# A change to a kernel

A Trainium2 kernel in raw Bass. Each change is traced through the code before it is run; then its result is given, and at the end why.

## The inputs

From the reference program:

~~~python
D_MODEL = 1024
BATCH = 1
SEQ = 512
DEPTH = 4
N_MIXERS = 3
N_MLA_LAYERS = (DEPTH + 2) // 3
N_SWA_LAYERS = (DEPTH + 1) // 3
N_FOX_LAYERS = DEPTH // 3
BLOCK = 128
NEG_INF = -1e30
RMS_EPS = 1e-6
LN_EPS = 1e-5
DEEPNORM_ALPHA = (2 * DEPTH) ** 0.25
DEEPNORM_BETA = (8 * DEPTH) ** -0.25
MLA_HEADS = 16
MLA_NOPE_DIM = 64
MLA_ROPE_DIM = 32
MLA_V_DIM = 64
MLA_Q_RANK = 384
MLA_KV_RANK = 256
ROPE_THETA = 10000.0
MLA_WIDTH = MLA_HEADS * MLA_V_DIM
MLA_IN = MLA_Q_RANK + MLA_KV_RANK + MLA_ROPE_DIM + MLA_WIDTH
SWA_Q_HEADS = 16
SWA_KV_HEADS = 4
SWA_GROUP = SWA_Q_HEADS // SWA_KV_HEADS
SWA_HEAD_DIM = 64
WINDOW = 128
SWA_WIDTH = SWA_Q_HEADS * SWA_HEAD_DIM
SWA_KV_WIDTH = SWA_KV_HEADS * SWA_HEAD_DIM
SWA_IN = 2 * SWA_WIDTH + 2 * SWA_KV_WIDTH
FOX_HEADS = 16
FOX_HEAD_DIM = 64
FOX_WIDTH = FOX_HEADS * FOX_HEAD_DIM
FOX_IN = 4 * FOX_WIDTH + FOX_HEADS
DEPTH_2 = 1
HEAD_DIM = 64
MIX_WIDTH = D_MODEL
GROUP_WIDTH = MIX_WIDTH // 4
CONV_WIDTH = 3
IDX_HEADS = 8
def setup_inputs(seed=0):
    out = dict(first_inputs(seed))
    for name, value in second_inputs(seed + 1).items():
        if name != "x":
            out[name + "_2"] = value
    return out
def setup_inputs(seed=0):
    import zlib
    import numpy as np
    out = dict(_drawn_inputs(seed))
    spreads = {}
    factors = {'mla_q_norm': 8.0, 'mla_kv_norm': 8.0, 'swa_sinks': 7.72, 'g_ple_2': 23.548}
    for name, (base, spread) in spreads.items():
        noise = np.random.default_rng([zlib.crc32(name.encode()), seed]).standard_normal(out[name].shape)
        drawn = base * np.exp(spread * noise) if base else spread * noise
        out[name] = jnp.asarray(drawn.astype(out[name].dtype))
    for name, factor in factors.items():
        out[name] = (out[name] * factor).astype(out[name].dtype)
    return out
~~~

## The kernel

This version passes the check below. Parts that the changes do not touch are left out, as marked.

~~~python
from contextlib import ExitStack
import numpy as np
import concourse.bass as bass
from concourse import mybir
F32 = mybir.dt.float32
F32R = mybir.dt.float32r
I32 = mybir.dt.int32
ALU = mybir.AluOpType
ACT = mybir.ActivationFunctionType
P = 128
S = 512
T = S // P
D = 1024
# ... lines 14 to 21 left out
HEADS = 16
# ... lines 23 to 31 left out
TOPK = min(256, S // 4)
# ... lines 33 to 37 left out
RING = 4
RAW = 3
LEAD = 3
UNIT = 1024
CAUSAL_KEYS = [128, 256, 384, 512]
WINDOW_KEYS = [128, 256, 256, 256]
VF_PARTS = [(0, 3), (3, 6), (6, 8)]
FOX_VALUES = {-1: 1, 2: 2, 5: 3}
OUT_ORDER = (0, 1, 2, 3, 6, 7, 4, 5)
# ... lines 47 to 52 stand in the diff
    units = []
    def tile(name, src, c0, n=P):
        units.append((name, KD, n, [(None, 0, n, reads(src, c0, c0 + n))], 0))
    def values(src, c0):
        for half in range(2):
            units.append(("v", KD // 2, 256, [(None, 0, 256, reads(src[half * 512:(half + 1) * 512, :], c0, c0 + 256))], 0))
# ... lines 59 to 61 left out
    def mla(j):
# ... lines 63 to 71 left out
        def rope(g):
            units.append(("q_rope", QR // P, P, [(None, ROPE * n, ROPE, reads(wq, (4 * g + h) * QH + HD, (4 * g + h + 1) * QH))
                                                 for n, h in enumerate((0, 2, 1, 3))], 0))
# ... lines 75 to 156 left out
    for lo, hi in ((0, KF_A), (KF_A, KF)):
# ... lines 158 to 162 left out
    rows("ple_proj", w["w_ple_proj_2"][0], 2)
    return units
def build(nc, w, consts, out):
    units = plan_units(w)
    ctx = ExitStack()
    with ctx:
        def sb(name, shape, dt=F32):
            return ctx.enter_context(nc.sbuf_tensor(name, shape, dt))
        def sem(name):
            return ctx.enter_context(nc.semaphore(name))
        XTh, XTl = sb("XTh", [P, KD, S], F32R), sb("XTl", [P, KD, S], F32R)
        OTh, OTl = sb("OTh", [P, KD, S], F32R), sb("OTl", [P, KD, S], F32R)
        QKh, QKl = sb("QKh", [P, 8, S], F32R), sb("QKl", [P, 8, S], F32R)
        AB = sb("AB", [P, 8192])
        x_tok = AB[:, 0:T * D].rearrange("p (t n) -> p t n", t=T)
        V = sb("V", [P, T, 256])
        VV = [V, sb("V_odd", [P, T, 256])]
        G = sb("G", [P, 8, S])
        PB = AB[:, T * D:8192]
        misc = sb("misc", [P, 1152])
        w_raw = sb("w_raw", [P, RAW, UNIT])
        w_hi, w_lo = sb("w_hi", [P, RING, UNIT], F32R), sb("w_lo", [P, RING, UNIT], F32R)
        ident = sb("ident", [P, P])
        swap_halves = sb("swap_halves", [P, P])
        zmask = sb("zmask", [P, S])
        ones = sb("ones", [P, P])
        otmp = sb("otmp", [P, S])
        mx, nb, rs, es, ri = (sb(n, [P, 2, 8]) for n in ("mx", "nb", "rs", "es", "ri"))
        sink, nsink = sb("sink", [P, HEADS]), sb("nsink", [P, HEADS])
# ... lines 192 to 207 left out
        banks = ctx.enter_context(nc.psum_tensor("banks", [P, 8, S], F32))
        bank = [banks[:, i, :] for i in range(8)]
# ... lines 210 to 217 left out
        YT = PB[:, 2048:3072]
        HT = [YT, PB[:, 3072:4096]]
        SBP = [[AB[:, 2560 + 2560 * b + 1280 * x:2560 + 2560 * b + 1280 * (x + 1)] for x in range(2)] for b in range(2)]
        PTP = [AB[:, 1280 * x:1280 * (x + 1)] for x in range(2)]
        raw_in = [sem(f"raw_in{i}") for i in range(RAW)]
        fixed = sem("fixed")
        hi_done = sem("hi_done")
        lo_done = sem("lo_done")
# ... lines 226 to 237 left out
        y_done = sem("y_done")
# ... lines 239 to 244 left out
        xt_hi, xt_lo = sem("xt_hi"), sem("xt_lo")
        x_in = [sem(f"x_in{t}") for t in range(T)]
        cst, pool_cst = sem("cst"), sem("pool_cst")
        vec_in = [sem(f"vec_in{i}") for i in range(6)]
        rope_in = [sem(f"rope_in{j}") for j in range(2)]
# ... lines 250 to 258 stand in the diff
        sq_done = sem("sq_done")
        c_tmp, c_hi, c_lo = sem("c_tmp"), sem("c_hi"), sem("c_lo")
        kr_done = sem("kr_done")
        rope_done = sem("rope_done")
        pool_s1 = sem("pool_s1")
        fx, fx_m, fz_done = sem("fx"), sem("fx_m"), sem("fz_done")
        idx_s, idx_r, idx_f = sem("idx_s"), sem("idx_r"), sem("idx_f")
        pool_r, pool_d = sem("pool_r"), sem("pool_d")
        ple_sg = sem("ple_sg")
# ... lines 268 to 273 left out
        fin = sem("fin")
        out_done = sem("out_done")
# ... lines 276 to 295 left out
        slot_at, raw_at, fix_at, n_fix = [0] * RAW, [], [], 0
        for u, unit in enumerate(units):
            slot_at[u % RAW] += 16 * len(unit[3])
            raw_at.append(slot_at[u % RAW])
            n_fix += 2 * unit[4]
            fix_at.append(n_fix)
        def view(t, u, ring):
            _, nk, ncol, _, _ = units[u]
            return t[:, u % ring, 0:nk * ncol].rearrange("p (k n) -> p k n", k=nk)
# ... lines 305 to 308 left out
        class Head:
            def __init__(self, q, k, rows, vb, v, keys, scale, bias, dst, gate=None, sink=None, sel=False, packed=0):
                self.q, self.k, self.rows, self.vb, self.v, self.keys, self.scale = q, k, rows, VV[vb], v, keys, scale
                self.bias, self.dst, self.gate, self.sink, self.sel, self.p0 = bias, dst, gate, sink, sel, packed
# ... lines 313 to 320 left out
        class Pair:
# ... lines 322 to 337 left out
            def s_col(self, t):
                ts = next(ts for ts in self.s_chunks if t in ts)
                return sum(self.keys[u] for u in ts[:ts.index(t)])
# ... lines 341 to 344 left out
        def causal(h):
            return lambda t: zmask[:, S - CAUSAL_KEYS[t]:S]
        def mla_pairs():
            return [Pair(3 + i % 2, i % 3, i // 2 % 2, [(i % 2 * 2 + x) * HD for x in range(2)], CAUSAL_KEYS, MLA_SCALE,
                         lambda t, x: zmask[:, S - CAUSAL_KEYS[t]:S], (OTh, OTl, MLA_OUT[i]), gate=i,
                         rope=(QKl if i % 2 else QKh)[:, 5 + i // 2 % 2, :]) for i in range(HEADS // 2)]
# ... lines 351 to 354 left out
        def fox_pairs():
            return [Pair(i % 3, 3 + i % 3, i // 2 % 2, [(i % 2 * 2 + x) * HD for x in range(2)], CAUSAL_KEYS, SCALE,
                         lambda t, x: zmask[:, S - CAUSAL_KEYS[t]:S], (OTh, OTl, i), gate=i,
                         aug=(QKl if i // 2 % 2 else QKh, ROPE * (i % 2), i // 2)) for i in range(HEADS // 2)]
        def rel_pairs():
            return [Pair(p, 4 + p, 1 - p // 2, [(p % 2 * 2 + x) * HD for x in range(2)], CAUSAL_KEYS, SCALE,
                         lambda t, x, p=p: G[:, (2 * p + x + 4) % 8, S - CAUSAL_KEYS[t]:S],
# ... lines 362 to 364 left out
        RELU = [PB[:, S * i:S * i + S] for i in range(4)]
        IW = PB[HD:HD + IDX_HEADS, 0:S]
# ... lines 367 to 373 left out
        COS, SIN = misc[:, 0:S], misc[:, S:2 * S]
        RA, RB = AB[:, 7680:8192], G[:, 7, :]
        SQ = [PB[:, S * i:S * (i + 1)] for i in range(5)]
        DV = [AB[:, 6656:7168], AB[:, 7168:7680]]
        SG = [PB[:, 0:512], PB[:, 512:1024]]
        Y3 = V[:, :, :].rearrange("p a b -> p (a b)")
# ... lines 380 to 387 stand in the diff
        @block.tensor
        def _(pe):
            c = Count()
            def three(o, ah, al, bh, bl, first, last):
                nc.tensor.matmul(o, ah, bh, start=first, stop=False, skip_group_check=True)
                nc.tensor.matmul(o, ah, bl, start=False, stop=False, skip_group_check=True)
                return nc.tensor.matmul(o, al, bh, start=False, stop=last, skip_group_check=True)
            def unit(name):
                assert units[c.u][0] == name, (name, units[c.u][0])
                pe.wait_ge(lo_done, c.u + 1)
                h, l = view(w_hi, c.u, RING), view(w_lo, c.u, RING)
                c.u += 1
                return h, l
            def begin(n=0):
                g = c.g + n
                if g in place:
                    return bank[place[g]]
                if g >= 2:
                    pe.wait_ge(bank_free[g % 2], g // 2)
                return bank[PROJ + g % 2]
# ... lines 408 to 417 left out
            def columns(part, lo, hi, first, last):
                h, l, o, n0 = part
                nk, m = h.shape[1], h.shape[2]
                for k in range(nk):
                    mm = three(o[0:m, lo - n0:hi - n0], h[:, k, :], l[:, k, :], XTh[:, k, lo:hi], XTl[:, k, lo:hi],
# ... lines 423 to 426 left out
            def tile(name, n0=0):
# ... lines 428 to 431 left out
                else:
                    h, l = unit(name)
                    mm = columns((h, l, begin(), n0), n0, S, True, True)
# ... lines 435 to 437 left out
            def open_half(name, n0=0):
# ... lines 439 to 441 left out
                h, l = unit(name)
                part = (h, l, begin(n), n0)
                columns(part, 256, S, True, False)
# ... lines 445 to 474 left out
            def values(head=0):
                parts = [unit("v"), unit("v")]
                for half in range(2):
                    o = begin()
                    for t in (2 * half, 2 * half + 1):
                        ts = slice(t * P, (t + 1) * P)
                        for k in range(KD):
                            h, l = parts[k // 4]
                            mm = three(o[:, 256 * (t % 2):256 * (t % 2) + 256], XTh[:, k, ts], XTl[:, k, ts],
# ... lines 484 to 488 left out
            def attention(heads, between=None):
                a0 = c.head
                def scores(i):
                    hd, a = heads[i], a0 + i
                    r = slice(0, hd.rows)
# ... lines 494 to 497 left out
                    for t in (0, 2, 1, 3):
                        if t != 2 and a:
                            pe.wait_ge(s_free, 3 * (a - 1) + S_BANK[t] + 1)
                        ts = slice(t * P, (t + 1) * P)
                        ks = slice((t + 1) * P - hd.keys[t], (t + 1) * P)
                        mm = three(bank[S_BANK[t]][:, S_COL[t]:S_COL[t] + hd.keys[t]],
                                   QKh[r, hd.q, ts], QKl[r, hd.q, ts], QKh[r, hd.k, ks], QKl[r, hd.k, ks], True, True)
# ... lines 505 to 540 left out
            def pair_attention(pairs, fill, ahead):
                a0, n_pairs = c.pair, len(pairs)
                t_first = [c.tch + 2 * len(pairs[0].t_chunks) * i for i in range(n_pairs)]
                def scores(i, ch):
# ... lines 545 to 558 left out
                    for t in pr.s_chunks[ch]:
                        ts, ks, cols = at(t)
# ... lines 561 to 566 left out
                    for t in pr.s_chunks[ch]:
                        ts, ks, cols = at(t)
# ... lines 569 to 653 left out
            def row_step(k, t, src, part, first, last):
                for half in range(2):
                    ah, al = src(k, slice(t * P, (t + 1) * P))
                    hs = slice(half * S, (half + 1) * S)
                    mm = three(bank[2 * t + half][:, :], ah, al, part[0][:, 0, hs], part[1][:, 0, hs], first, last)
                return mm
# ... lines 660 to 674 left out
            def out_rows(name, n, src, first=True, last=True, turned=None, turn_at=None, chunk_at=None, early=None):
# ... lines 676 to 702 left out
                parts = []
# ... lines 704 to 706 left out
                for n_row, t in enumerate(ROWS):
                    for i in range(held):
# ... lines 709 to 713 left out
                        if i == held - 1:
                            mm.then_inc(y_done, 1)
# ... lines 716 to 735 left out
            def of(*tiles):
                return lambda k, ts: (tiles[0][:, k, ts], tiles[1][:, k, ts])
            def mla(j):
# ... lines 739 to 774 left out
                def swapped(g):
                    pe.wait_ge(swap_made, 2)
# ... lines 777 to 790 left out
                def vals(g):
                    h, l = kv[-1]
                    for half in range(2):
                        o = begin()
                        for t in (2 * half, 2 * half + 1):
                            ts = slice(t * P, (t + 1) * P)
# ... lines 797 to 835 left out
            pe.wait_ge(ident_in, 16)
# ... lines 837 to 872 left out
            def value_part(o, t, n):
                ts = slice(t * P, (t + 1) * P)
# ... lines 875 to 902 left out
            def fill(i, pos):
                if i == -2:
                    if pos == 0:
# ... lines 906 to 910 left out
                        for t in range(T):
                            mm = nc.tensor.matmul(o[0:HEADS, t * P:S], FT[:, t, :], TRI[:, 0:S - t * P], start=(t == 0),
# ... lines 913 to 926 left out
            pair_attention(fox_pairs(), fill, lambda k: out_ahead("out", of(OTh, OTl), k))
            out_rows("out", KD, of(OTh, OTl), turned=lambda t: x_tok[:, t, :], turn_at=TURNS["ln"], early=early_ln("c", "c", "c"))
# ... lines 929 to 942 left out
            def idx_block(n):
                t, h0 = 1 + n // 2, n % 2 * 4
                keys = CAUSAL_KEYS[t]
                qs = slice((t - 1) * P, t * P)
# ... lines 947 to 950 left out
                for half in range(2):
                    for p, (qp, kp) in enumerate(((QKh, QKh), (QKh, QKl), (QKl, QKh))):
                        for x in range(2):
                            r = slice(HD * x, HD * x + HD)
                            mm = nc.tensor.matmul(bank[2 * half + x][:, 0:keys], qp[r, h0 // 2 + half, qs], kp[r, 4, 0:keys],
# ... lines 956 to 983 left out
            def src(k, ts):
                return OTh[:, OUT_ORDER[k], ts], OTl[:, OUT_ORDER[k], ts]
# ... lines 986 to 991 left out
            def ple_step(k, t):
                row_step(k, t, of(XTh, XTl), ple[k], k == 0, False)
            def ple_early(turn):
                for k in range(4):
                    ple.append(unit("ple_gate"))
# ... lines 997 to 1003 left out
            for lo, hi in ((0, KF_A), (KF_A, KF)):
# ... lines 1005 to 1008 left out
                out_rows("down", hi - lo, lambda k, ts: (ff_dst[lo + k][0][:, ff_dst[lo + k][2], ts],
                                                         ff_dst[lo + k][1][:, ff_dst[lo + k][2], ts]),
# ... lines 1011 to 1024 left out
            src = of(XTh, XTl)
            for k in range(4):
                gone.append(mid(row_step(k, ROWS[3], src, ple[k], k == 0, False)))
            for k in range(4, KD - 2):
                part = unit("ple_gate")
                for t in range(T):
                    mm = row_step(k, t, src, part, False, False)
# ... lines 1032 to 1049 stand in the diff
                    project(t - 1)
            project(T - 1)
            gone.extend([(y_done, c.tile)] * 4)
        NU = len(gone)
        @block.sync
        def _(sp):
            sp.dma_start(ident[:, :], consts["ident"]).then_inc(ident_in, 16)
            def tokens(t):
                sp.dma_start(x_tok[:, t, :], w["x"][0, t * P:(t + 1) * P, :]).then_inc(x_in[t], 16)
            tokens(ROWS[0])
            tokens(ROWS[1])
            conv0 = next(u for u, x in enumerate(units) if x[0] == "conv")
            def bias_rows(h):
                for q in range(4):
                    src = scratch[h].rearrange("q l -> (q l)")[P - 1 - 32 * q:P - 1 - 32 * q + 32 * (REL_L - 1)]
                    sp.dma_start(G[32 * q:32 * q + 32, h, :], src.rearrange("(q l) -> q l", l=REL_L - 1)[:, 0:S]).then_inc(rel_in, 16)
            for u in range(NU):
                if u >= RAW:
                    sp.wait_ge(lo_done, u - RAW + 1)
# ... lines 1069 to 1071 left out
                for k, c0, n, src in units[u][3]:
                    dst = view(w_raw, u, RAW)
# ... lines 1074 to 1076 left out
                        dst = dst[:, k, c0:c0 + n]
                        if len(src.shape) == 3:
                            dst = dst.rearrange("p (h c) -> p h c", c=HD)
                    sp.dma_start(dst, src).then_inc(raw_in[u % RAW], 16)
                if u == conv0:
                    sp.wait_ge(rel_dma, 16 * 8)
# ... lines 1083 to 1092 stand in the diff
            def split(u):
                if u >= NU:
                    return
                act.wait_ge(raw_in[u % RAW], raw_at[u])
                if units[u][4]:
                    act.wait_ge(fixed, fix_at[u])
                if u >= RING:
                    act.wait_ge(*gone[u - RING])
                nc.scalar.activation(view(w_hi, u, RING), view(w_raw, u, RAW), ACT.Copy).then_inc(hi_done, 1)
            def early():
                split(c.u + LEAD)
                c.early = True
            def advance(n=1):
                for _ in range(n):
                    if not c.early:
                        split(c.u + LEAD)
                    c.early = False
                    c.u += 1
            def vectors(i, *names):
                groups_stored(act, c.g)
                for n, v in enumerate(names):
                    act.dma_start(vec[n], v.partition_broadcast(P)).then_inc(vec_in[i], 16)
            def group():
                act.wait_ge(grp, c.g + 1)
                c.g += 1
                return bank[place.get(c.g - 1, PROJ + (c.g - 1) % 2)]
# ... lines 1119 to 1123 left out
            def pair(slot):
                o = group()
                hi(QKh[0:HD, slot, :], o[0:HD, :])
                hi(QKh[0:HD, slot + 1, :], o[HD:P, :])
            def doubled(slot):
                o = group()
                for n in range(2):
                    for x in range(2):
                        hi(QKh[HD * x:HD * x + HD, slot + n, :], o[HD * n:HD * n + HD, :])
# ... lines 1133 to 1143 left out
            def gate(i):
                o = group()
                nc.scalar.activation(G[:, i, :], o[:, :], ACT.Tanh, scale=0.5).then_inc(g_hi, 1)
# ... lines 1147 to 1151 left out
            def attention(heads, between=None):
                a0 = c.head
                def exps(i):
# ... lines 1155 to 1161 left out
                    if hd.sink is not None:
                        ins = nc.scalar.activation(es[:, b, 0:4], nb[:, b, 0:4], ACT.Exp, bias=sink[:, hd.sink:hd.sink + 1])
                    ins.then_inc(exp_done, 1)
                def turned(i):
# ... lines 1166 to 1168 left out
                    for n, j in enumerate((0, 1, 2)):
                        act.wait_ge(t_done, 3 * a + n + 1)
                        width = hd.pn[j] + (P if j == 1 else 0)
                        nc.scalar.activation(PT[:, hd.pt[j]:hd.pt[j] + width], bank[PT_BANK[j]][:, 0:width], ACT.Copy)\
# ... lines 1173 to 1194 left out
            def pair_attention(pairs, fill):
                a0, n_pairs = c.pair, len(pairs)
                def exps(i, x):
# ... lines 1198 to 1206 left out
                    if pr.sinks is not None:
                        ins = nc.scalar.activation(es[:, b, n0:n0 + 4], nb[:, b, n0:n0 + 4], ACT.Exp,
                                                   bias=sink[:, pr.sinks[x]:pr.sinks[x] + 1])
# ... lines 1210 to 1220 left out
                def turned(i):
# ... lines 1222 to 1224 left out
                    for x in range(2):
                        for js in pr.t_chunks:
                            act.wait_ge(pt_done, c.tch + 1)
                            width = pr.t_width(js)
                            nc.scalar.activation(PTP[x][:, pr.pt[js[0]]:pr.pt[js[0]] + width],
                                                 bank[4 + c.tch % 2][:, 0:width], ACT.Copy).then_inc(pt_free, 1)
# ... lines 1231 to 1270 left out
            def spill(t):
                act.dma_start(x_spill[t], x_tok[:, t, :]).then_inc(x_out, 16)
                c.spill += 1
            def reload(src, *tiles):
                if c.spill:
                    act.wait_ge(x_out, 16 * c.spill)
                for t in tiles:
                    act.dma_start(x_tok[:, t, :], src(t)).then_inc(x_back[t], 16)
            def turned_tile(t, save=False):
                ts = slice(t * P, (t + 1) * P)
                for half in range(2):
                    act.wait_ge(xt_done, c.xt + 1)
                    c.xt += 1
                    nc.scalar.activation(XTh[:, 4 * half:4 * half + 4, ts],
                                         bank[2 * t + half][:, :].rearrange("p (k n) -> p k n", k=4), ACT.Copy)\
                        .then_inc(xt_hi, 1)
                if save:
                    spill(t)
# ... lines 1289 to 1319 left out
            def y_squares(t, last_saved):
                if last_saved and t == T - 1:
                    act.wait_ge(y_sum, 1)
                else:
                    act.wait_ge(y_done, c.tile + 1)
# ... lines 1325 to 1329 left out
            def rms_tail(n, src=None, last_saved=False):
# ... lines 1331 to 1338 left out
                for i in range(T):
                    if i == T - 1:
                        advance(2)
                    if i >= 2:
                        turned_tile(ROWS[i - 2])
# ... lines 1344 to 1346 left out
                advance(LEAD - 2)
                x_squares(ROWS[T - 1])
                turned_tile(ROWS[2])
                early()
                turned_tile(ROWS[3])
            def layer_tail_normed(src, gain):
                advance(KD - LEAD - 1)
# ... lines 1354 to 1356 left out
                act.dma_start(V[:, :, :].rearrange("p a b -> p (a b)"), gain.partition_broadcast(P)).then_inc(gain_in, 16)
# ... lines 1358 to 1362 left out
                turned_tile(ROWS[0], True)
                turned_tile(ROWS[1], True)
                advance(LEAD - 1)
# ... lines 1366 to 1370 left out
                turned_tile(ROWS[2], True)
                turned_tile(ROWS[3], True)
                c.tile += T
            def rope_tables(j):
                for n in range(4):
                    rows = slice(ROPE * n, ROPE * n + ROPE)
                    act.dma_start(COS[rows, :], consts["rope"][0:ROPE, :]).then_inc(rope_in[j], 16)
                    act.dma_start(SIN[rows, :], consts["rope"][ROPE:2 * ROPE, :]).then_inc(rope_in[j], 16)
            def mla(j):
                def latent(i):
# ... lines 1381 to 1383 left out
                    stored(nc.scalar.activation(G[:, 2 + i, :], o[:, :], ACT.Copy))
# ... lines 1385 to 1394 left out
                from_tmp(QKh[0:ROPE, 7, :], RA[0:ROPE, :])
                act.wait_ge(g_hi, c.hi)
                for n in range(1, 4):
                    nc.scalar.activation(QKh[ROPE * n:ROPE * n + ROPE, 7, :], QKh[0:ROPE, 7, :].bitcast(F32), ACT.Copy).then_inc(kr_done, 1)
                def high_latents(lo, hi):
                    for i in range(lo, hi):
                        act.wait_ge(c_tmp, 5 * j + i + 1)
                        nc.scalar.activation(OTh[:, i, :], G[:, 2 + i, :], ACT.Copy).then_inc(c_hi, 1)
# ... lines 1403 to 1407 left out
                def query(p):
                    advance()
                    hi(QKh[:, 3 + p % 2, :], group()[:, :])
# ... lines 1411 to 1413 left out
                def rotated(g):
                    c.g += 1
                    from_tmp(QKh[:, 5 + g % 2, :], RA)
                    hi(QKl[:, 5 + g % 2, :], RA)
                def keys(g):
                    advance()
                    for x in range(2):
                        hi(QKh[:, (2 * g + x) % 3, :], group()[:, :])
# ... lines 1422 to 1453 left out
                groups_stored(act, c.g)
                src = (lambda t: x_spill[t]) if j else (lambda t: w["x"][0, t * P:(t + 1) * P, :])
                reload(src, ROWS[0])
                vectors(3 * j, w["ln_g"][3 * j], w["ln_b"][3 * j])
                if j:
# ... lines 1459 to 1470 stand in the diff
                nc.scalar.activation(dst[:, :, x, :], src[:, :, 1 - x, :], ACT.Copy).then_inc(swap_made, 1)
            act.wait_ge(pool_cst, 2)
            rope_tables(0)
            mla(0)
            act.wait_ge(xt_lo, c.xt)
            act.dma_start(misc[:, 0:256], consts["window"]).then_inc(win_in, 16)
            act.dma_start(REL_1H, consts["onehot"]).then_inc(onehot_in, 16)
            def query_pair(p):
                advance()
                hi(QKh[:, 4 + p % 4, :], group()[:, :])
# ... lines 1481 to 1510 left out
            act.dma_start(TRI, consts["tri"]).then_inc(tri_in, 16)
# ... lines 1512 to 1525 left out
            def aug_rows(g):
                rows = QKl if g % 2 else QKh
# ... lines 1528 to 1530 left out
            def pair_tile(slot):
                advance()
                hi(QKh[:, slot, :], group()[:, :])
# ... lines 1534 to 1573 left out
            for x in range(2):
                hi(QKh[HD * x:HD * x + HD, 4, :], o[0:HD, :])
            def index_query(i):
                advance()
                hi(QKh[:, i, 0:S - P], group()[:, 0:S - P])
            index_query(0)
            index_query(1)
# ... lines 1581 to 1586 stand in the diff
            for i in range(4):
                r = HD * (i % 2)
                act.dma_start(POOL_W[i // 2][r:r + HD, r:r + HD], w["pool_w_2"][0, i]).then_inc(pool_in, 16)
            index_query(3)
            def idx_block(n):
                keys = CAUSAL_KEYS[1 + n // 2]
                for h in range(4):
# ... lines 1594 to 1598 left out
                    nc.scalar.activation(RELU[h][:, 0:keys], bank[h][:, 0:keys], ACT.Relu).then_inc(idx_r, 1)
            def pair_tile(slot):
                advance()
                hi(QKh[:, slot, :], group()[:, :])
# ... lines 1603 to 1640 left out
            for lo, hi_m in ((0, KF_A), (KF_A, KF)):
# ... lines 1642 to 1648 left out
                if lo == 0:
                    advance(hi_m)
                    act.wait_ge(w_mid, mark["y3"])
                    for half in range(2):
                        nc.scalar.activation(Y3[:, half * S:half * S + S], bank[6 + half][:, :], ACT.Copy).then_inc(y3, 1)
            vectors(5, w["g_ffn_post_2"][0], w["g_ple_2"][0])
            rms_tail(KF - KF_A, last_saved=True)
            for cc in range(2):
                hi(QKh[:, cc, :], group()[:, :])
            advance(KD + 2)
            for t in range(T):
                act.wait_ge(y_done, c.tile + max(1, 2 * t))
                for half in range(2):
                    ins = nc.scalar.activation(G[:, 2 * t + half, :], bank[2 * t + half][:, :], ACT.Sigmoid)
                ins.then_inc(ple_sg, 1)
        @block.vector
        def _(dve):
            c = Count()
            def link(ins):
                ins.then_inc(chain, 1)
                c.own += 1
                dve.wait_ge(chain, c.own)
            def group():
                dve.wait_ge(grp, c.g + 1)
                c.g += 1
                return bank[place.get(c.g - 1, PROJ + (c.g - 1) % 2)]
            def stored(ins):
                ins.then_inc(bank_free[(c.g - 1) % 2], 1)
            def lo(dst, src, h):
                c.hi += 1
                dve.wait_ge(g_hi, c.hi)
                return nc.vector.tensor_tensor(dst, src, h.bitcast(F32), ALU.subtract)
            def pair(slot):
                o = group()
                lo(QKl[0:HD, slot, :], o[0:HD, :], QKh[0:HD, slot, :])
                stored(lo(QKl[0:HD, slot + 1, :], o[HD:P, :], QKh[0:HD, slot + 1, :]))
            def doubled(slot):
                o = group()
                dve.wait_ge(g_hi, c.hi + 4)
                for n in range(2):
                    for x in range(2):
                        ins = lo(QKl[HD * x:HD * x + HD, slot + n, :], o[HD * n:HD * n + HD, :], QKh[HD * x:HD * x + HD, slot + n, :])
# ... lines 1691 to 1695 left out
            def rotate_first(n, shift):
                rows = slice(0, n)
                o = group()
                ins = nc.vector.tensor_tensor(RA[rows, :], o[rows, :], COS[rows, :], ALU.mult)
# ... lines 1700 to 1703 left out
            def rotate_rest(n, shift):
                rows = slice(0, n)
                o = rotated.pop() if shift else group()
                stored(nc.vector.tensor_tensor(RB[rows, :], o[shift:shift + n, :], SIN[shift:shift + n, :], ALU.mult))
                groups_stored(dve, c.g)
                nc.vector.tensor_tensor(RA[rows, :], RA[rows, :], RB[rows, :], ALU.add).then_inc(g_tmp, 1)
# ... lines 1710 to 1895 left out
            def low(t):
                ts = slice(t * P, (t + 1) * P)
                for half in range(2):
                    dve.wait_ge(xt_hi, c.xt + 1)
                    c.xt += 1
                    ks = slice(4 * half, 4 * half + 4)
                    nc.vector.tensor_tensor(XTl[:, ks, ts], bank[2 * t + half][:, :].rearrange("p (k n) -> p k n", k=4),
                                            XTh[:, ks, ts].bitcast(F32), ALU.subtract).then_inc(xt_lo, 1)
# ... lines 1904 to 1906 left out
            def h_norm(n, t, gain):
# ... lines 1908 to 1910 left out
                nc.vector.scalar_tensor_tensor(HT[t % 2], x_tok[:, t, :], r, gain, ALU.mult, ALU.mult).then_inc(src_done, 1)
            def ln_tail(i):
                xt0[0] = c.xt
                def make(n, t):
# ... lines 1915 to 1917 left out
                    dve.wait_ge(y_done, c.tile + 1)
# ... lines 1919 to 1943 left out
                for n in range(T):
                    make(n, ROWS[n])
                    if n:
                        low(ROWS[n - 1])
                low(ROWS[T - 1])
            def rms_tail(n, last_saved=False):
                xt0[0] = c.xt
                def make(i, t):
# ... lines 1952 to 1957 left out
                    if last_saved and t == T - 1:
                        dve.wait_ge(y_done, c.tile)
                        nc.vector.tensor_tensor(y, y, Y3, ALU.add).then_inc(y_sum, 1)
                    r = inverse()
                    link(nc.vector.scalar_tensor_tensor(y, y, r, vec[0], ALU.mult, ALU.mult))
                    nc.vector.tensor_tensor(x_tok[:, t, :], x_tok[:, t, :], y, ALU.add).then_inc(x_new, 1)
                for i in range(T):
                    if i >= 2:
                        low(ROWS[i - 2])
# ... lines 1967 to 1970 left out
                low(ROWS[2])
                low(ROWS[3])
            def mla(j):
                def inverse_root(n, g):
                    groups_stored(dve, g)
                    link(nc.vector.reciprocal(DV[n], DV[n]))
                def scaled(n, lo, hi):
                    for i in range(lo, hi):
                        nc.vector.scalar_tensor_tensor(G[:, 2 + i, :], G[:, 2 + i, :], qg[:, j, i:i + 1], DV[n],
                                                       ALU.mult, ALU.mult).then_inc(c_tmp, 1)
                def low_latent(i):
                    dve.wait_ge(c_hi, 5 * j + i + 1)
                    nc.vector.tensor_tensor(OTl[:, i, :], G[:, 2 + i, :], OTh[:, i, :].bitcast(F32), ALU.subtract).then_inc(c_lo, 1)
# ... lines 1984 to 1991 left out
                lo(QKl[0:ROPE, 7, :], RA[0:ROPE, :], QKh[0:ROPE, 7, :]).then_inc(kr_done, 1)
                dve.wait_ge(kr_done, 7 * j + 4)
                for n in range(1, 4):
                    nc.vector.tensor_copy(QKl[ROPE * n:ROPE * n + ROPE, 7, :], QKl[0:ROPE, 7, :].bitcast(F32)).then_inc(kr_done, 1)
# ... lines 1996 to 2007 left out
                def query(p):
                    o = group()
                    stored(lo(QKl[:, 3 + p % 2, :], o[:, :], QKh[:, 3 + p % 2, :]))
                def rope(g):
                    o = group()
                    nc.vector.tensor_tensor(RA, o[:, :], COS, ALU.mult)
# ... lines 2014 to 2019 left out
                def low_rope(g, p):
                    rows = (QKl if p else QKh)[:, 5 + g % 2, :]
                    dve.wait_ge(g_hi, hi_rope[g] + p)
                    for x in range(2):
                        r = HD * x + ROPE * p
                        o = HD * x + ROPE * (1 - p)
                        ins = nc.vector.tensor_tensor(rows[o:o + ROPE, :], RA[r:r + ROPE, :], rows[r:r + ROPE, :].bitcast(F32), ALU.subtract)
                    ins.then_inc(rope_done, 1)
                def keys(g):
                    for x in range(2):
                        o = group()
                        stored(lo(QKl[:, (2 * g + x) % 3, :], o[:, :], QKh[:, (2 * g + x) % 3, :]))
                def fill(i, pos):
# ... lines 2033 to 2058 left out
                    elif pos == 1 and i < 7:
                        n = 6 if i == 5 else (3, 4, 5, 7)[i // 2]
                        gate(n)
                        gate_at[n] = c.g
                    elif pos == 2 and i < 6 and i % 2 == 0:
# ... lines 2064 to 2072 stand in the diff
            for i in range(2):
                doubled(2 * i)
            def query_pair(p):
                o = group()
                stored(lo(QKl[:, 4 + p % 4, :], o[:, :], QKh[:, 4 + p % 4, :]))
            query_pair(0)
# ... lines 2079 to 2091 left out
            for rows in (QKh, QKl):
# ... lines 2093 to 2096 left out
            for t in range(T):
                ins = nc.vector.tensor_tensor(FZ[:, HEADS * t:HEADS * t + HEADS], FZ[:, HEADS * t:HEADS * t + HEADS], bf[:, :], ALU.add)
            ins.then_inc(fz_done, 1)
            dve.wait_ge(own, 3)
            for y in range(2):
                z, soft = (v.rearrange("p (q y x) -> p q y x", y=2, x=2)[:, :, y, :] for v in (FZ, FA))
                swapped = FT[:, :, :].rearrange("p t (g x y) -> p (t g) x y", x=2, y=2)[:, :, :, y]
                ins = nc.vector.scalar_tensor_tensor(swapped, z, 0.0, soft, ALU.min, ALU.subtract)
            ins.then_inc(fx, 1)
            def pair_tile(slot):
                o = group()
                stored(lo(QKl[:, slot, :], o[:, :], QKh[:, slot, :]))
            def fill(i, pos):
                if i == -2:
                    if pos == 0:
# ... lines 2112 to 2116 left out
                        for ch, sc in ((7, 1.0 / SCALE), (6, -1.0 / SCALE)):
                            ins = nc.vector.scalar_tensor_tensor(OTl[0:HEADS, ch, :], o[0:HEADS, :], sc,
                                                                 OTh[0:HEADS, ch, :].bitcast(F32), ALU.mult, ALU.subtract)
# ... lines 2120 to 2139 left out
            lo(QKl[0:HD, 4, :], o[0:HD, :], QKh[0:HD, 4, :])
            stored(lo(QKl[HD:P, 4, :], o[0:HD, :], QKh[HD:P, 4, :]))
            for i in range(4):
                o = group()
                stored(lo(QKl[:, i, 0:S - P], o[:, 0:S - P], QKh[:, i, 0:S - P]))
# ... lines 2145 to 2147 left out
            def idx_block(n):
                t, h0 = 1 + n // 2, n % 2 * 4
                for h in range(4):
# ... lines 2151 to 2153 left out
                    if h0 + h == 0:
                        ins = nc.vector.tensor_scalar(WORK[t], r, weight, None, ALU.mult)
                    else:
                        dve.wait_ge(idx_f, 4 * n + h)
                        ins = nc.vector.scalar_tensor_tensor(WORK[t], r, weight, WORK[t], ALU.mult, ALU.add)
                    ins.then_inc(idx_f, 1)
                if h0:
                    dve.wait_ge(idx_f, 4 * n + 4)
                    link(nc.vector.scalar_tensor_tensor(WORK[t], WORK[t], IDX_SCALE, zmask[:, S - CAUSAL_KEYS[t]:S],
                                                        ALU.mult, ALU.add))
            rounds = [t for t in range(1, T) for _ in range(TOPK // 8)]
            def top(n):
                for _ in range(min(n, len(rounds))):
                    t = rounds.pop(0)
                    link(nc.vector.max(top8[:, :], WORK[t]))
                    link(nc.vector.match_replace(WORK[t], top8[:, :], WORK[t], TAKEN))
            nc.vector.memset(CONV_H[:, 0:2], 0.0)
            for cc in range(2):
# ... lines 2172 to 2179 left out
                stored(nc.vector.tensor_tensor(CONV_H[:, 2:514], o[:, :], CONV_A, ALU.mult))
                groups_stored(dve, c.g)
                link(nc.vector.tensor_scalar(CONV_Y, CONV_H[:, 0:512], conv_w[:, cc, 0:1], None, ALU.mult))
                for tap in (1, 2):
                    link(nc.vector.scalar_tensor_tensor(CONV_Y, CONV_H[:, tap:tap + 512], conv_w[:, cc, tap:tap + 1], CONV_Y,
                                                        ALU.mult, ALU.add))
# ... lines 2186 to 2189 left out
                stored(nc.vector.tensor_tensor(otmp[:, :], o[:, :], CONV_Y, ALU.mult))
# ... lines 2191 to 2195 left out
            def pooled(cc):
                o = group()
                groups_stored(dve, c.g - 1)
                stored(nc.vector.tensor_scalar(otmp[:, :], o[:, :], pool_s[:, cc:cc + 1], None, ALU.mult))
# ... lines 2200 to 2202 left out
            def pair_tile(slot):
                o = group()
                stored(lo(QKl[:, slot, :], o[:, :], QKh[:, slot, :]))
# ... lines 2206 to 2218 left out
            def fill(i, pos):
                if pos == 3 and i == -2:
                    top(1)
                elif pos == 3 and i == -1:
                    top(48)
                    link(nc.vector.tensor_scalar(misc[:, :], misc[:, :], TAKEN / 2, NEG, ALU.is_gt, ALU.mult))
# ... lines 2225 to 2235 left out
            for lo_m, hi_m in ((0, KF_A), (KF_A, KF)):
                for m in range(lo_m, hi_m):
# ... lines 2238 to 2240 left out
                    h, l, ch = ff_dst[m]
                    nc.vector.tensor_tensor(otmp[:, :], o[:, :], SG[m % 2], ALU.mult).then_inc(g_tmp, 1)
                    stored(lo(l[:, ch, :], otmp[:, :], h[:, ch, :]))
            dve.wait_ge(y3, 2)
            rms_tail(5, last_saved=True)
# ... lines 2246 to 2261 stand in the diff
                pool.dma_start(dst, src).then_inc(cst, 16)
            pool.memset(eps[:, 0:1], RMS_EPS)
            pool.memset(eps[:, 1:2], LN_EPS)
            pool.memset(ones[:, :], 1.0).then_inc(pool_cst, 1)
            pool.wait_ge(pool_cst, 1)
            pool.memset(rel_t[BUCKETS:BUCKETS + 1, :], 1.0).then_inc(pool_cst, 1)
            def fix(u):
                if u < NU and units[u][4]:
                    _, nk, ncol, _, _ = units[u]
                    pool.wait_ge(raw_in[u % RAW], raw_at[u])
                    v = w_raw[:, u % RAW, 0:nk * ncol].rearrange("p (k n) -> p k n", k=nk)
                    src = v[:, :, 0:ncol // 2].rearrange("p k (h c) -> p k h c", c=ROPE)
                    dst = v[:, :, ncol // 2:ncol].rearrange("p k (h c) -> p k h c", c=ROPE)
                    pool.tensor_copy(dst[:, :, :, 0:16], src[:, :, :, 16:32]).then_inc(fixed, 1)
                    pool.tensor_copy(dst[:, :, :, 16:32], src[:, :, :, 0:16]).then_inc(fixed, 1)
            pool0, pool1 = (u for u, x in enumerate(units) if x[0] == "pool")
            def window_sums(cc):
# ... lines 2279 to 2282 left out
                def link(ins):
                    ins.then_inc(pool_s1, 1)
                    done[0] += 1
                    pool.wait_ge(pool_s1, done[0])
                def doubled(dst, src, by):
                    link(pool.tensor_tensor(dst[:, 16:528], src[:, 16:528], src[:, 16 - by:528 - by], ALU.add))
# ... lines 2289 to 2292 left out
                    doubled(b2, b1, 8)
                for b, rows in ((b1, slice(0, HD)), (b2, slice(HD, P))):
                    link(pool.tensor_tensor(b[rows, 16:528], b[rows, 16:528], V2[rows, cc, :], ALU.mult))
                    ins = pool.tensor_tensor(v0[rows, 16:528], b[rows, 16:528], v0[rows, 16:528], ALU.subtract)
                    if b is b1:
                        link(ins)
# ... lines 2299 to 2306 stand in the diff
                                   ALU.subtract).then_inc(lo_done, 1)
                if u == pool0 + 3:
                    window_sums(0)
                elif u == pool1 + 3:
                    window_sums(1)
_INS = ["x", "ln_g", "ln_b", "mla_w_in", "mla_q_norm", "mla_w_q_up", "mla_kv_norm", "mla_w_kv_up", "mla_w_out",
        "swa_w_in", "swa_sinks", "swa_w_out", "fox_w_in", "fox_b_f", "fox_w_out", "p_2", "rel_bias_2", "g_mix_pre_2",
        "w_in_2", "conv_w_2", "pool_w_2", "pool_scale_2", "w_out_2", "g_mix_post_2", "g_ffn_pre_2", "w_gate_up_2",
        "w_down_2", "g_ffn_post_2", "g_ple_2", "w_ple_gate_2", "w_ple_proj_2"]
def tables():
    f = np.float32
    q, k = np.arange(P)[:, None], np.arange(P)[None, :]
    zmask = np.zeros((P, S), f)
    zmask[:, S - P:] = np.where(k <= q, f(0), f(NEG))
    tri = np.ones((P, S), f)
    tri[:, 0:P] = (k >= q).astype(f)
    inv = f(10000.0) ** (-np.arange(0, ROPE, 2, dtype=f) / f(ROPE))
    ang = (np.arange(S, dtype=f)[:, None] * inv[None, :]).T.astype(f)
# ... lines 2325 to 2328 left out
    counts = np.zeros((P, 2, S), f)
    for i, n in enumerate((2, 4, 8, 16)):
        counts[HD * (i % 2):HD * (i % 2) + HD, i // 2, :] = f(1) / np.minimum(np.arange(S) + 1, n).astype(f)
    d = S - 1 - np.arange(REL_L)
# ... lines 2333 to 2338 left out
    return {"ident": np.eye(P, dtype=f), "zmask": zmask, "tri": tri, "rope": rope, "window": window, "counts": counts,
            "onehot": onehot}
def kernel(**inputs):
    cols = {n: np.asarray(inputs[n]) for n in ("mla_q_norm", "mla_kv_norm", "fox_b_f", "pool_scale_2", "rel_bias_2", "conv_w_2")}
    inputs = dict(inputs)
    inputs["mla_q_norm"] = cols["mla_q_norm"].reshape(2, 3, P).transpose(2, 0, 1)
    inputs["mla_kv_norm"] = cols["mla_kv_norm"].reshape(2, 2, P).transpose(2, 0, 1)
    inputs["fox_b_f"] = cols["fox_b_f"].reshape(HEADS, 1)
    inputs["pool_scale_2"] = cols["pool_scale_2"].reshape(2, P).T
    inputs["rel_bias_2"] = cols["rel_bias_2"].T
    inputs["conv_w_2"] = cols["conv_w_2"].reshape(3, 2, P).transpose(2, 1, 0)
# ... lines 2350 to 2352 left out
    arrays, w, consts = {}, {}, {}
    for group, names in ((w, {n: inputs[n] for n in _INS}), (consts, tables())):
# ... lines 2355 to 2358 left out
    out = nc.dram_tensor("out_dram", (1, S, D), F32, kind="ExternalOutput").ap()
    build(nc, w, consts, out)
    r = _run(nc, [arrays], core_ids=[0])
    return r.results[0]["out_dram"]
~~~

## The check

Each version is built for the chip and then run in the instruction-level simulator with its race detector on. The run must end, and the outputs must be finite and agree with the reference within bounds. A version can fail by a data race, a semaphore race, a deadlock, NaN or inf, wrong values, a read of memory that it has not written, or a refusal by the build. The simulator fills memory that was never written with NaN and refuses most reads of bytes that still belong to an earlier tile.

## Change 1, to the kernel above

~~~diff
--- before.py
+++ after.py
@@ -47,6 +47,7 @@
 ROWS = (3, 2, 1, 0)
 TURNS = {"ln": {(1, 3): 0, (2, 3): 1, (3, 3): 2}, "rms": {(2, 2): 0, (3, 1): 1}, "ln_rms": {(3, 1): 0, (3, 2): 1}}
 MLA_OUT = [5, 6, 7, 3, 4, 0, 1, 2]
+LAST_PIECES = [(0, 512), (512, 768), (768, 1024)]
 def reads(src, c0, c1):
     return src[:, c0:c1].rearrange("(k p) n -> p k n", p=P)
 def plan_units(w):
@@ -250,9 +251,9 @@
         win_in, tri_in, pool_in, p_in, rel_in, onehot_in, rel_dma = (
             sem(n) for n in ("win_in", "tri_in", "pool_in", "p_in", "rel_in", "onehot_in", "rel_dma"))
         aug_in = [sem(f"aug_in{p}") for p in range(4)]
-        ident_in = sem("ident_in")
+        ident_in, zmask_in = sem("ident_in"), sem("zmask_in")
+        swap_made = sem("swap_made")
         gain_in = sem("gain_in")
-        swap_made = sem("swap_made")
         ln_var = sem("ln_var")
         own = sem("own")
         chain = sem("chain")
@@ -380,8 +381,7 @@
         V2 = V[:, :, :].rearrange("p (c a) b -> p c (a b)", c=2)
         ff_dst = [(QKh, QKl, m) if m < 8 else (OTh, OTl, m - 8) for m in range(KF_A)]
         ff_dst += [(QKh, QKl, m) for m in range(KF - KF_A)]
-        CONSTANTS = [(zmask[:, :], consts["zmask"]),
-                     (sink[:, :], w["swa_sinks"][0].partition_broadcast(P)),
+        CONSTANTS = [(sink[:, :], w["swa_sinks"][0].partition_broadcast(P)),
                      (bf[:, :], w["fox_b_f"].rearrange("h o -> (h o)").partition_broadcast(P)), (pool_s[:, :], w["pool_scale_2"]), (rel_t[0:BUCKETS, :], w["rel_bias_2"]),
                      (conv_w[:, :, :], w["conv_w_2"]), (qg[:, :, 0:3], w["mla_q_norm"]), (qg[:, :, 3:5], w["mla_kv_norm"])]
         N_CST = 16 * len(CONSTANTS)
@@ -1032,18 +1032,27 @@
                 gone.append(mid(mm))
             parts = []
             def project(t):
+                if t == 0:
+                    parts.extend([unit("ple_proj"), unit("ple_proj")])
                 pe.wait_ge(ple_sg, t + 1)
-                for i in range(2):
-                    mm = row_step(i, t, of(QKh, QKl), parts[2 + i], i == 0, i == 1)
-                mm.then_inc(y_done, 1)
-                c.tile += 1
+                if t < T - 1:
+                    for i in range(2):
+                        mm = row_step(i, t, of(QKh, QKl), parts[2 + i], i == 0, i == 1)
+                    mm.then_inc(y_done, 1)
+                    c.tile += 1
+                    return
+                ts = slice(t * P, (t + 1) * P)
+                for lo, hi in LAST_PIECES:
+                    for i in range(2):
+                        mm = three(bank[2 * t + lo // S][:, lo % S:lo % S + hi - lo], QKh[:, i, ts], QKl[:, i, ts],
+                                   parts[2 + i][0][:, 0, lo:hi], parts[2 + i][1][:, 0, lo:hi], i == 0, i == 1)
+                    mm.then_inc(y_done, 1)
+                    c.tile += 1
             for t in range(T):
                 for i in range(2):
                     if t == 0:
                         parts.append(unit("ple_gate"))
                     mm = row_step(KD - 2 + i, t, src, parts[i], False, i == 1)
-                if t == 0:
-                    parts += [unit("ple_proj"), unit("ple_proj")]
                 mm.then_inc(y_done, 1)
                 c.tile += 1
                 if t:
@@ -1083,10 +1092,13 @@
                     sp.wait_ge(xt_lo, mark["mixed"])
                 if conv0 <= u < conv0 + 8:
                     bias_rows(u - conv0)
-            for t in range(T):
+            for t in range(T - 1):
                 sp.wait_ge(fin, t + 1)
                 sp.dma_start(out[0, t * P:(t + 1) * P, :], x_tok[:, t, :]).then_inc(out_done, 16)
-            sp.wait_ge(out_done, 16 * T)
+            for n, (lo, hi) in enumerate(LAST_PIECES):
+                sp.wait_ge(fin, T + n)
+                sp.dma_start(out[0, S - P:S, lo:hi], x_tok[:, T - 1, lo:hi]).then_inc(out_done, 16)
+            sp.wait_ge(out_done, 16 * (T - 1 + len(LAST_PIECES)))
         @block.scalar
         def _(act):
             c = Count()
@@ -1459,12 +1471,13 @@
                     layer_tail_normed(src, w["g_mix_pre_2"][0])
                 else:
                     layer_tail(src, save=True)
-            for n, t in enumerate(ROWS):
-                turned_tile(t)
-                if n == 1:
-                    split(0)
-                    split(1)
-            split(2)
+            turned_tile(ROWS[0])
+            turned_tile(ROWS[1])
+            for u in range(LEAD):
+                split(u)
+            act.dma_start(zmask[:, :], consts["zmask"]).then_inc(zmask_in, 16)
+            turned_tile(ROWS[2])
+            turned_tile(ROWS[3])
             act.wait_ge(ident_in, 16)
             for x in range(2):
                 dst, src = (v[:, :].rearrange("p (g s n) -> p g s n", g=4, s=2) for v in (swap_halves, ident))
@@ -1581,6 +1594,7 @@
             index_query(2)
             stored(nc.scalar.activation(iw_t[:, :, :], group()[:, 0:3 * IDX_HEADS].rearrange("p (t h) -> p t h", t=3), ACT.Copy))
             act.dma_start(V2, consts["counts"]).then_inc(pool_in, 16)
+            act.wait_ge(zmask_in, 16)
             nc.scalar.activation(PB[:, 3840:4096], zmask[:, 0:256], ACT.Copy).then_inc(own, 1)
             c.own += 1
             act.wait_ge(own, c.own)
@@ -2064,9 +2078,15 @@
                         query(i + 3)
                 pair_attention(mla_pairs(), fill)
                 ln_tail(3 * j)
-            for t in ROWS:
-                low(t)
+            low(ROWS[0])
+            low(ROWS[1])
+            dve.wait_ge(hi_done, 1)
+            nc.vector.tensor_tensor(view(w_lo, 0, RING), view(w_raw, 0, RAW), view(w_hi, 0, RING).bitcast(F32),
+                                    ALU.subtract).then_inc(lo_done, 1)
+            low(ROWS[2])
+            low(ROWS[3])
             dve.wait_ge(cst, N_CST)
+            dve.wait_ge(zmask_in, 16)
             dve.wait_ge(ident_in, 16)
             nc.vector.tensor_scalar(nsink[:, :], sink[:, :], -1.0, None, ALU.mult)
             mla(0)
@@ -2246,16 +2266,24 @@
             for cc in range(2):
                 o = group()
                 stored(lo(QKl[:, cc, :], o[:, :], QKh[:, cc, :]))
-            for t in range(T):
+            for t in range(T - 1):
                 dve.wait_ge(ple_sg, t + 1)
                 if t:
                     dve.wait_ge(fin, t)
-                dve.wait_ge(y_done, c.tile + min(2 * t + 3, 2 * T))
+                dve.wait_ge(y_done, c.tile + 2 * t + 3)
                 for half in range(2):
                     hs = slice(half * S, half * S + S)
                     ins = nc.vector.tensor_tensor(YT[:, hs], bank[2 * t + half][:, :], G[:, 2 * t + half, :], ALU.mult)
                 link(ins)
                 nc.vector.tensor_tensor(x_tok[:, t, :], x_tok[:, t, :], YT, ALU.add).then_inc(fin, 1)
+            t = T - 1
+            dve.wait_ge(ple_sg, T)
+            dve.wait_ge(fin, T - 1)
+            for n, (lo, hi) in enumerate(LAST_PIECES):
+                dve.wait_ge(y_done, c.tile + 2 * T + n)
+                cols = slice(lo % S, lo % S + hi - lo)
+                link(nc.vector.tensor_tensor(YT[:, lo:hi], bank[2 * t + lo // S][:, cols], G[:, 2 * t + lo // S, cols], ALU.mult))
+                nc.vector.tensor_tensor(x_tok[:, t, lo:hi], x_tok[:, t, lo:hi], YT[:, lo:hi], ALU.add).then_inc(fin, 1)
         @block.gpsimd
         def _(pool):
             for dst, src in CONSTANTS:
@@ -2299,8 +2327,8 @@
                 ins.then_inc(pool_d, 1)
                 pool.wait_ge(pool_d, cc + 1)
             pool.wait_ge(pool_cst, 2)
-            fix(0)
-            for u in range(NU):
+            pool.wait_ge(lo_done, 1)
+            for u in range(1, NU):
                 fix(u + 1)
                 pool.wait_ge(hi_done, u + 1)
                 pool.tensor_tensor(view(w_lo, u, RING), view(w_raw, u, RAW), view(w_hi, u, RING).bitcast(F32),
~~~

### Trace

1. The hunks, in order.
- `LAST_PIECES = [(0, 512), (512, 768), (768, 1024)]` is added.
- New semaphore `zmask_in`; `swap_made` only moves.
- `zmask` leaves `CONSTANTS`; `N_CST` goes from 16 × 8 to 16 × 7.
- PE `project`: the two `unit("ple_proj")` calls move into `project(0)`; tile 3 is projected in three pieces into banks 6 and 7, with one `y_done` increment each.
- SP: three whole-tile stores, three piece stores; waits on `fin` and `out_done` change.
- ACT start: `split(0..2)` after two turned tiles, then the `zmask` DMA on `zmask_in`.
- ACT: `wait_ge(zmask_in, 16)` before the copy into `PB[:, 3840:4096]`.
- DVE start: computes `w_lo` of unit 0, increments `lo_done`, waits on `zmask_in`.
- DVE end: tile 3 is handled in pieces; touches `YT`, banks 6 and 7, `G[:, 6]`, `G[:, 7]`, `fin`.
- Pool: `fix(0)` is dropped, `wait_ge(lo_done, 1)` is added, the loop starts at `u = 1`.

2. `zmask` and `cst`. The writer is `act.dma_start(zmask[:, :], consts["zmask"])`, a plain fp32 copy. DVE waits `zmask_in >= 16` before `mla(0)`; ACT waits before its copy. `zmask_in` has one DMA, so 16 is met one way only. `N_CST = 16 * len(CONSTANTS)` = 112 equals seven DMAs. Readers on other engines, if any, lie in lines left out.

3. `lo_done` with two producers. Can value 1 be met by Pool? Pool's first increment, for `u = 1`, comes after `pool.wait_ge(lo_done, 1)`, so value 1 is the DVE's. Then `u = 1` gives 2 and `u = NU - 1` gives NU, as `unit` expects with `c.u + 1`. The DVE reads `view(w_hi, 0, RING)` after `hi_done >= 1`, which `split(0)` raises after `raw_in[0]`; that also covers the read of `w_raw`. The output is F32R, as in `lo` and `low`. SP refills raw slot 0 at `u = 3` after `lo_done >= 1`, which follows the DVE read.

4. Start-up cycle? ACT: `turned_tile(3)`, `turned_tile(2)`, `split(0)`, `split(1)`, `split(2)`. Those wait on `raw_in` and, for a flagged unit, on `fixed`; `u < RING` skips `gone`. DVE waits `hi_done >= 1` after `low(2)`; `split(0)` needs nothing from DVE. No cycle through these lines.

5. Removed and skipped fixes. The old code ran `fix(0)`, then `fix(u + 1)` from `u = 0`, so `fix(1)`. The new loop starts with `fix(2)`; `fix(0)` and `fix(1)` both go. Each acts only `if u < NU and units[u][4]`. If unit 0 or 1 had that flag, `split` would wait on `fixed` for ever. Every printed `units.append` (`tile`, `values`, `rope`) passes 0; the first units of `mla(0)` are in lines left out. The printed lines show no flagged unit.

6. `unit` order. `parts` is gate, gate at `t = 0`, then proj, proj in `project(0)`, called in trip `t = 1`. Trip 1 uses `parts[0]` and `parts[1]` only; `project` uses `parts[2 + i]`. The name order checked by the assert is unchanged, and the waits on `lo_done` only come later.

7. `y_done` counts, base `c.tile` = B. PE order: gate 0 → B+1, gate 1 → B+2, project 0 → B+3, gate 2 → B+4, project 1 → B+5, gate 3 → B+6, project 2 → B+7, pieces → B+8, B+9, B+10. ACT waits B+1, B+2, B+4, B+6: the gates. DVE waits `2 * t + 3` = B+3, B+5, B+7, then `2 * T + n` = B+8, B+9, B+10. All match. `gone.extend([(y_done, c.tile)] * 4)` takes B+10.

8. Accumulation in the pieces, `t = 3`. Piece 0: `bank[6][:, 0:512]`. Piece 1: `lo // S` = 1, `bank[7][:, 0:256]`. Piece 2: `lo % S` = 256, `bank[7][:, 256:512]`. Each piece is a closed group, `start` on its first matmul. Piece 2's `start` clears written-bits over bank 7 but not data, so piece 1's finished sums stay. `pe.wait_ge(ple_sg, 4)` orders these writes after the sigmoid reads of banks 6 and 7. The weight slices `[:, 0, lo:hi]` stay inside 1024 columns.

9. Concurrent use of bank 7. DVE `n = 0` waits B+8 and reads bank 6 while PE writes bank 7: different banks. DVE `n = 1` waits `y_done >= c.tile + 2 * T + 1` = B+9 and reads `bank[7][:, 0:256]` on all 128 partitions. B+9 is raised by the last matmul of piece 1. PE then issues the six matmuls of piece 2 into `bank[7][:, 256:512]`, also on 128 partitions. Does anything hold them back? The loop `for lo, hi in LAST_PIECES` on PE has no wait inside; the only wait is `ple_sg >= 4` before it. Does the DVE read wait for piece 2? That needs B+10, which only `n = 2` asks for. The other DVE waits, `ple_sg >= 4`, `fin >= 3` and `chain`, come from ACT and DVE work that precedes piece 2. So a TensorE write and a VectorE read of the same bank and quadrants are unordered. The Trainium skill, "PSUM — Partial Sum Buffer", states that two engines in one bank and quadrant collide even at disjoint columns, and that guarding goes by bank, not by address. The columns 0:256 and 256:512 being disjoint does not separate them.

10. Rest of the DVE tail. `dve.wait_ge(fin, T - 1)` orders the `YT` writes after tile 2's add has read `YT`. The three pieces use disjoint `YT` ranges, and `link` orders each multiply before its add. `G[:, 6, 0:512]`, `G[:, 7, 0:256]`, `G[:, 7, 256:512]` are written before `ple_sg` reaches 4. Each multiply has one PSUM input. `n = 2` reads bank 7 after B+10, when PE has finished.

11. Stores. `fin` runs 1, 2, 3 for tiles 0 to 2, then 4, 5, 6. SP waits `T + n` = 4, 5, 6 and reads `x_tok[:, 3, lo:hi]`; later adds write other columns. `out_done` totals 16 × 6 = 96, which is the final wait, met only when all six land. The DRAM ranges are disjoint and cover rows 384 to 512.

12. Weighing. Semaphore counts close (steps 3, 7, 11) and values would be right (step 8). The dropped `fix(1)` would hang early only if unit 1 is flagged, which no printed line shows. The one fault in the printed lines is step 9: the DVE read of `bank[7][:, 0:256]` against the matmuls into `bank[7][:, 256:512]`. The missing order is structural and holds on every schedule. The run is expected to stop near its end with a PSUM bank conflict; it would pass only if the detector tracked PSUM by address alone.

Verdict before the run: it fails with a data race (chance of passing: 17 in 100).

### Result

The version failed with a data race.

~~~text
PsumBankConflict: PSUM bank conflict (core 0): DVE READ(banks) and the earlier PE WRITE(banks) both use PSUM bank 7, partitions 0-31, and nothing orders them: the earlier instruction is PE instruction #9035 and engine DVE is only synchronized with PE instructions through #9029.
Prior Instruction I-10465 :  PE Matmult out=[dt.float32@banks_set+3840:[[4096, 128], [1, 256]]] in=[dt.float32r@w_hi_set+1792:[[4096, 128], [1, 256]], dt.float32r@QKl_set+896:[[4096, 128], [1, 128]]] start_tensor_calc=False stop_tensor_calc=True tile_size=(128, 128) tile_position=(0, 0)  update:S[y_done]++1
Current Instruction I-16544 : DVE TensorTensor wait:S[y_done]>=33 out=[dt.float32@AB_set+6656:[[8192, 128], [1, 256]]] in=[dt.float32@banks_set+3584:[[4096, 128], [1, 256]], dt.float32@G_set+3584:[[4096, 128], [1, 256]]] op=AluOpType.mult  update:S[chain]++1
~~~

## Trying a fix

Step 9 found it. PE #9035 is piece 2's last matmul, writing `banks` at 3840 (bank 7, column 256); DVE I-16544 reads from 3584 after `y_done` 33, so B is 24. #9029, six matmuls earlier, ends piece 1. The read must wait for 34; changing its wait leaves all three pieces intact.

~~~diff
--- before.py
+++ after.py
@@ -2281,5 +2281,5 @@
             dve.wait_ge(fin, T - 1)
             for n, (lo, hi) in enumerate(LAST_PIECES):
-                dve.wait_ge(y_done, c.tile + 2 * T + n)
+                dve.wait_ge(y_done, c.tile + 2 * T + min(2 * n, 2))
                 cols = slice(lo % S, lo % S + hi - lo)
                 link(nc.vector.tensor_tensor(YT[:, lo:hi], bank[2 * t + lo // S][:, cols], G[:, 2 * t + lo // S, cols], ALU.mult))
~~~

The offsets become 0, 2, 2: piece 0 reads bank 6 after B+8, while pieces 1 and 2 read bank 7 only after B+10, the last PE write. The matmuls of piece 2 wait for nothing that the DVE does after piece 0, so no deadlock arises. Counts of `fin`, `chain` and `out_done` stay. The remaining risk is a fault hidden in the last adds or stores, which steps 10 and 11 found ordered. Chance of passing: 93 in 100.

The patched version passed the check.

The run confirms that the tail's race is gone with the final wait on B+10; the patched version was not run on a chip. The patch cures the fault, since no PE write to bank 7 is left when the DVE reads it. It gives up the overlap of piece 1's multiply, add and store with piece 2's matmuls; piece 0 keeps its own. The printed lines show no other place to mend.

## Why change 1 failed

The deciding rule is in the Trainium skill, "PSUM — Partial Sum Buffer": two engines in one bank and quadrant collide even at disjoint columns. Before the change, `min(2 * t + 3, 2 * T)` gave 8 for tile 3, so both of its reads waited for PE's last increment and no matmul was left to collide with.

On a chip (not run), an overlap in time would raise `PSUM_COLLISION`, and the read would likely return wrong data.

The trace in hindsight. Step 9 decided it, with the right pair, bank and columns. One clause there is false: the other DVE waits come from work "that precedes piece 2". Only `ple_sg >= 4` is ordered before piece 2; `fin >= 3` and `chain` follow `y_done` at B+7 and B+8 and are merely independent of it. The finding is unaffected. Step 5 rested on left-out lines for the flags of units 0 and 1; the patched version also skips `fix(0)` and `fix(1)` and passes, so no hang comes from that. Step 2 left other readers of `zmask` open; the patched version keeps those lines and draws no report.

To carry over. When a matmul output is split into pieces so that a reader can start early, compute each piece's PSUM bank and check that no piece is read while a later piece is written to the same bank and quadrant. Disjoint columns do not separate them. The read can wait for the last write to that bank and quadrant, the later write can wait for the read, or one piece can move to another bank, where its writes must be ordered against the accesses of other engines to the same quadrants.
